# A change to a kernel

A Trainium2 kernel in Tile. Each change is traced through the code before it is run; then its result is given, and at the end why.

## The inputs

From the reference program:

~~~python
D_MODEL = 2048
BATCH = 1
SEQ = 512
DEPTH = 1
DEC_BATCH = 8
DEC_SEQ = 8
PAST_LEN = 1024
PAGE_SIZE = 128
DH_A = 128
H_A = (D_MODEL // 2) // DH_A
H_IDX = 16
D_IDX = 64
TOPK_MAX = 256
Q_BLOCK = 128
DK_B = 128
DV_B = 256
H_B = (D_MODEL // 2) // DV_B
GATE_RANK = 16
GATE_TAU = 16.0
GLA_CHUNK = 64
ROPE_THETA = 10000.0
EPS = 1e-6
NEG_BIG = -1e30
MIX_WIDTH = H_A * DH_A + H_B * DV_B
IN_SPLITS = (H_A * DH_A, H_A * DH_A, H_A * DH_A, H_A * DH_A,
             H_IDX * D_IDX, D_IDX, H_IDX,
             H_B * DK_B, H_B * DK_B, H_B * DV_B, H_B * DV_B, GATE_RANK)
IN_WIDTH = sum(IN_SPLITS)
kernel_name = 'hymba_dsa_gla_step'
_drawn_inputs = setup_inputs
def setup_inputs(seed: int = 0) -> dict:
    key = jax.random.key(seed)
    ks = jax.random.split(key, 16)
    n_pages = PAST_LEN // PAGE_SIZE
    used = DEC_BATCH * n_pages
    n_pool = used + used // 4
    f32 = jnp.float32
    x_prompt = jax.random.normal(ks[0], (BATCH, SEQ, D_MODEL), f32)
    x_sample = jax.random.normal(ks[1], (DEC_BATCH, DEC_SEQ, D_MODEL), f32)
    cache_k = jax.random.normal(ks[2], (DEPTH, n_pool, PAGE_SIZE, H_A, DH_A), f32)
    cache_v = jax.random.normal(ks[3], (DEPTH, n_pool, PAGE_SIZE, H_A, DH_A), f32)
    cache_idx_k = jax.random.normal(ks[4], (DEPTH, n_pool, PAGE_SIZE, D_IDX), f32)
    state_gla = jax.random.normal(ks[5], (DEPTH, DEC_BATCH, H_B, DK_B, DV_B), f32)
    page_table = jax.random.permutation(ks[6], n_pool)[:used].reshape(DEC_BATCH, n_pages).astype(jnp.int32)
    norm_in = 1.0 + 0.02 * jax.random.normal(ks[7], (DEPTH, D_MODEL), f32)
    w_in = jax.random.normal(ks[8], (DEPTH, D_MODEL, IN_WIDTH), f32) * (D_MODEL ** -0.5)
    w_gate_up = jax.random.normal(ks[9], (DEPTH, GATE_RANK, H_B * DK_B), f32) * (GATE_RANK ** -0.5)
    b_gate = 0.1 * jax.random.normal(ks[10], (DEPTH, H_B * DK_B), f32)
    gla_norm = 1.0 + 0.02 * jax.random.normal(ks[11], (DEPTH, DV_B), f32)
    w_out = jax.random.normal(ks[12], (DEPTH, MIX_WIDTH, D_MODEL), f32) * (MIX_WIDTH ** -0.5)
    norm_f = 1.0 + 0.02 * jax.random.normal(ks[13], (D_MODEL,), f32)
    return {'x_prompt': x_prompt, 'x_sample': x_sample, 'cache_k': cache_k, 'cache_v': cache_v,
            'cache_idx_k': cache_idx_k, 'state_gla': state_gla, 'page_table': page_table,
            'norm_in': norm_in, 'w_in': w_in, 'w_gate_up': w_gate_up, 'b_gate': b_gate,
            'gla_norm': gla_norm, 'w_out': w_out, 'norm_f': norm_f}
def setup_inputs(seed=0):
    import zlib
    import numpy as np
    out = dict(_drawn_inputs(seed))
    spreads = {}
    factors = {}
    for name, (base, spread) in spreads.items():
        noise = np.random.default_rng([zlib.crc32(name.encode()), seed]).standard_normal(out[name].shape)
        drawn = base * np.exp(spread * noise) if base else spread * noise
        out[name] = __import__('jax').numpy.asarray(drawn.astype(out[name].dtype))
    for name, factor in factors.items():
        out[name] = (out[name] * factor).astype(out[name].dtype)
    return out
~~~

## The kernel

This version passes the check below. Parts that the changes do not touch are left out, as marked.

~~~python
import math
from contextlib import ExitStack
import numpy as np
import concourse.bass as bass
import concourse.tile as tile
from concourse import mybir
F32 = mybir.dt.float32
F32R = mybir.dt.float32r
BF16 = mybir.dt.bfloat16
U8 = mybir.dt.uint8
I32 = mybir.dt.int32
AF = mybir.ActivationFunctionType
ALU = mybir.AluOpType
AX = mybir.AxisListType
PSUM = bass.MemoryType.PSUM
P = 128
D = 2048
NK = D // P
TP = 512
TS = 64
T = TP + TS
HT = T // 2
NB = 8
DT = 8
HA = 8
DH = 128
HI = 16
DI = 64
HB = 4
DV = 256
NPAGE = 8
PAST = 1024
EPS = 1e-6
NEG = -1e30
LOW = -3e38
SCALE = DH ** -0.5
LEVELS = (64, 32, 16, 8, 4, 2, 1)
COL = dict(qa=0, ka=1024, va=2048, ga=3072, qi=4096, ki=5120, wi=5184, qb=5200, kb=5712, vb=6224, gb=7248, ab=8272)
def block_columns():
# ... lines 40 to 52 left out
    for i in range(8):
        blocks.append(list(range(COL["gb"] + 128 * i, COL["gb"] + 128 * (i + 1))))
    return blocks
BLOCKS = block_columns()
NBLK = len(BLOCKS)
def shape_constants():
    f = np.float32
    pos = np.concatenate([np.arange(TP), np.tile(PAST + np.arange(DT), NB)]).astype(f)
    def tables(half):
        inv = np.power(f(10000.0), (-np.arange(half, dtype=f) / f(half))).astype(f)
        ang = (pos[None, :] * inv[:, None]).astype(f)
        c, s = np.cos(ang).astype(f), np.sin(ang).astype(f)
        return np.concatenate([c, c], 0), np.concatenate([-s, s], 0)
    c128, s128 = tables(64)
    c64, s64 = tables(32)
# ... lines 68 to 93 left out
    lm = []
    for b in LEVELS[2:]:
        lm.append((s_ // (2 * b) == t_ // (2 * b)) & (s_ % (2 * b) < b) & (t_ % (2 * b) >= b))
    lm.append(s_ == t_)
    lm = np.stack(lm, 1).astype(np.float32)
    return {k: np.ascontiguousarray(v, dtype=np.float32) for k, v in parts.items()}, lm
def build(tc, I, O):
    nc = tc.nc
    ve, se, pe, po_, sy = nc.vector, nc.scalar, nc.tensor, nc.gpsimd, nc.sync
    NPOOL = I["ck"].shape[0]
    WOFF = 400
    KVB = 3
    def pool(name, bufs=1, side="left", **kw):
        st = ExitStack()
        p = st.enter_context(tc.tile_pool(name=name, bufs=bufs, side=side, reuse_waits="tile", **kw))
        return p, st
    def v2(ap):
        return ap.rearrange("p (j t) -> p j t", j=2)
    cp, cp_s = pool("const")
    xp, xp_s = pool("x", 16)
    wp, wp_s = pool("w", 3)
    ev, ev_s = pool("ev", 1)
    pg, pg_s = pool("pg", 2, space=PSUM)
    pm, pm_s = pool("pm", 3, space=PSUM)
    def cload(name, rows, cols, eng=sy, pl=cp):
        t = pl.tile([P, cols], F32, name="c_" + name)
        eng.dma_start(t[:rows], I["k_" + name][:rows])
        return t
    paged = []
    def page_dma(dst, src, ix, n):
        with ExitStack() as st:
            if len(paged) >= 3:
                st.enter_context(tc.issue_after(paged[-3]))
            _, v = nc.values_load_multi_w_load_instructions(
                ptab[0:1, ix : ix + n], engines=[mybir.EngineType.SP], min_val=0, max_val=NPOOL - 1,
                skip_runtime_bounds_check_because="page_table holds page numbers of the pool",
            )
            for j in range(n):
                d = sy.dma_start(dst(j), src(bass.ds(v[j], 1)))
        paged.append(d.ins if hasattr(d, "ins") else d)
    eps = cp.tile([P, 1], F32, name="eps")
    ve.memset(eps, EPS)
    se.activation(eps, eps, AF.Copy)
    gn_in = cp.tile([P, NK], F32, name="gn_in")
# ... lines 138 to 142 left out
    def wload(src, extra=None):
        with tc.high_priority(offset=WOFF):
            raw = wp.tile([P, 1024], F32, name="w_raw", tag="w_raw", bufs=2)
            sy.dma_start(raw, src)
            hi = (extra or wp).tile([P, 1024], F32R, name="w_hi", tag="w_hi")
            se.copy(hi, raw)
            lo = (extra or wp).tile([P, 1024], F32R, name="w_lo", tag="w_lo")
            lo_eng[0].tensor_tensor(out=lo, in0=raw, in1=hi.bitcast(F32), op=ALU.subtract)
        return hi, lo
    xraw = []
    ssum = [p0.tile([P, T], F32, name=f"ssum{i}") for i in range(2)]
    first_w = {}
    def first_piece(b, k):
        pl = p0 if b else wp
        if k % 8 == 0:
            raw = pl.tile([P, 1024], F32, name="w_raw", tag="w_raw", bufs=2)
            hi = pl.tile([P, 1024], F32R, name="w_hi", tag="w_hi", bufs=2 if b else 3)
            lo = pl.tile([P, 1024], F32R, name="w_lo", tag="w_lo", bufs=2 if b else 3)
            first_w[b, k // 8] = raw, hi, lo
        raw, hi, lo = first_w[b, k // 8]
        c = slice(P * (k % 8), P * (k % 8) + 2 * P)
        sy.dma_start(raw[:, c], I["w"][b, :, k : k + 2, :])
        se.copy(hi[:, c], raw[:, c])
        ve.tensor_tensor(out=lo[:, c], in0=raw[:, c], in1=hi[:, c].bitcast(F32), op=ALU.subtract)
    def split_x(k):
        xk = p0.tile([P, T], F32, name=f"xr{k}")
        sy.dma_start(xk, I["xT"][:, k : k + 1, :])
        if k % 2 == 0:
            for b in range(2):
                first_piece(b, k)
        h = xp.tile([P, T], F32R, name="xh", tag="xh")
        se.activation(h, xk, AF.Copy, scale=gn_in[:, k : k + 1])
        l = xp.tile([P, T], F32R, name="xl", tag="xl")
        ve.scalar_tensor_tensor(out=l, in0=xk, scalar=gn_in[:, k : k + 1], in1=h.bitcast(F32), op0=ALU.mult, op1=ALU.subtract)
        xh.append(h)
        xl.append(l)
        a = k % 2
        q = ssum[a] if k < 2 else ev.tile([P, T], F32, name="sq", tag=f"e{a}", bufs=2)
        if a:
            po_.tensor_tensor(out=q, in0=xk, in1=xk, op=ALU.mult)
        else:
            se.activation(q, xk, AF.Square)
        if k >= 2:
            (ve, po_)[a].tensor_tensor(out=ssum[a], in0=ssum[a], in1=q, op=ALU.add)
    def kmm(ps, k, hi, lo):
        wh = hi[:, (k % 8) * P : (k % 8 + 1) * P]
        wl = lo[:, (k % 8) * P : (k % 8 + 1) * P]
        for n, (wt, xt) in enumerate(((wh, xh[k]), (wl, xh[k]), (wh, xl[k]))):
            for j in range(2):
                pe.matmul(
                    ps[:, j, :HT], wt, xt[:, j * HT : (j + 1) * HT],
                    start=(k == 0 and n == 0), stop=(k == NK - 1 and n == 2),
                )
    def gemm(b):
        ps = pg.tile([P, 2, 512], F32, name="ps_g", tag="ps_g")
        for half in range(2):
            hi, lo = wload(I["w"][b, :, 8 * half : 8 * half + 8, :])
            for k in range(8 * half, 8 * half + 8):
                kmm(ps, k, hi, lo)
        return ps[:, :, :HT]
    def mm1(name):
        return pm.tile([P, 512], F32, name=name, tag="pm")
    psf = [pg.tile([P, 2, 512], F32, name="ps_g", tag="ps_g") for _ in range(2)]
    for k in range(NK):
        split_x(k)
        for b in range(2):
            _, hi, lo = first_w[b, k // 8]
            kmm(psf[b], k, hi, lo)
    pr0 = []
    for b in range(2):
        t = sm.tile([P, T], F32, name=f"raw{b}", tag=("vaS", "gaS")[b])
        (se.copy if b == 0 else ve.tensor_copy)(v2(t), psf[b][:, :, :HT])
        pr0.append(v2(t))
    ps0 = pr0[0]
    ones = p0.tile([P, P], F32, name="ones")
    ve.memset(ones, 1.0)
    ident = cload("ident", P, P)
    ve.tensor_tensor(out=ssum[0], in0=ssum[0], in1=ssum[1], op=ALU.add)
    rstd = cp.tile([P, T], F32, name="rstd")
    for j in range(2):
# ... lines 223 to 228 left out
    sel32 = p0.tile([P, 256], F32, name="sel32")
    sy.dma_start(sel32, I["k_sel"])
    selw = cp.tile([P, 256], BF16, name="selw")
    po_.tensor_copy(selw, sel32)
    lm = cp.tile([P, 6, 32], U8, name="lm")
    lm32 = p0.tile([P, 6, 32], F32, name="lm32")
# ... lines 235 to 237 left out
    gnorm = cp.tile([P, 2], F32, name="gnorm")
    sy.dma_start(gnorm, I["gla_norm"])
    bgate = cp.tile([P, HB], F32, name="bgate")
    sy.dma_start(bgate, I["b_gate"])
    ptab = cp.tile([1, NB * NPAGE], I32, name="ptab")
    sy.dma_start(ptab, I["page_table"])
    p0_s.close()
    abS = cp.tile([P, T], F32R, name="abS")
    boff = [None, 0, 256, 640]
    biasS = cp.tile([P, PAST + TS], BF16, name="biasS")
    dr = ExitStack()
    dp = dr.enter_context(tc.tile_pool(name="spill", bufs=1, space=bass.MemoryType.DRAM))
    spill_a = [dp.tile([P, TP], F32, name=f"sa{h}") for h in range(HA)]
    spill_o = [dp.tile([P, T], F32, name=f"so{h}") for h in range(HA)]
    qaS = sm.tile([P, HA, TS], F32, name="qaS")
    kaS = sm.tile([P, HA, TS], F32, name="kaS")
    vaS = sm.tile([TS, HA * DH], F32, name="vaS", tag="vaS")
    gaS = sm.tile([P, HA, TS], F32, name="gaS", tag="gaS")
# ... lines 256 to 266 left out
    kiT = ev.tile([DI, T], F32, name="kiT", tag="e1", bufs=2)
    t2 = ev.tile([P, T], F32, name="ev_sw", tag="e0", bufs=2)
# ... lines 269 to 274 left out
    ab = ev.tile([P, T], F32, name="ab", tag="e0", bufs=2)
# ... lines 276 to 278 left out
    wiT = ev.tile([16, T], F32, name="wiT", tag="e1", bufs=2)
    ve.scalar_tensor_tensor(out=v2(wiT), in0=ps0[96:112], scalar=1.0 / 32.0, in1=v2(rstd[96:112]), op0=ALU.mult, op1=ALU.mult)
    kih = pa.tile([P, T], F32R, name="kih")
    kil = pa.tile([P, T], F32R, name="kil")
# ... lines 283 to 288 left out
    wtok = pa.tile([P, 48], F32, name="wtok")
# ... lines 290 to 292 left out
    wall = pa.tile([P, NB, 32], F32, name="wall")
# ... lines 294 to 300 left out
    qiS = pa.tile([P, NB, HI, DT], F32R, name="qiS")
    sc = [None] + [pb.tile([P, P * (i + 1)], F32, name=f"sc{i}") for i in range(1, 4)]
    def idx_block(blk):
        ps = gemm(1 + blk) if blk else pr0[1]
        sw = ev.tile([P, T], F32, name="ev_sw", tag="e0", bufs=2)
# ... lines 306 to 308 left out
        t1 = ev.tile([P, T], F32, name="ev_t1", tag="e1", bufs=2)
# ... lines 310 to 312 left out
        for e in range(2):
# ... lines 314 to 316 left out
            qs = pa.tile([P, 448], F32R, name="qis", bufs=2)
# ... lines 318 to 325 left out
            for i in range(1, 4):
                n = P * (i + 1)
                pq = mm1("pq")
                qc = slice(P * (i - 1), P * i)
                pe.matmul(pq[:, :n], qs[:, qc], kih[:, :n], start=True, stop=False)
                pe.matmul(pq[:, :n], qs[r, qc], kil[r, :n], start=False, stop=True)
                rl = pa.tile([P, 512], F32, name="rl", bufs=4)
                se.activation(rl[:, :n], pq[:, :n], AF.Relu)
# ... lines 334 to 343 left out
    sS = pb.tile([P, PAST + DT], F32, name="sS")
    def sample_scores():
        lq = [qiS[:, b].rearrange("p h t -> p (h t)") for b in range(NB)]
        for half in range(2):
            acc = mm1("pacc")
            for grp in range(2):
                rls = []
                for m in range(4):
                    b = 2 * m + grp
                    hr = slice(64 * (m % 2), 64 * (m % 2) + 64)
                    if m % 2 == 0:
                        kc = pa.tile([P, 512], F32, name="kc", bufs=2)
                        kcl = pa.tile([P, 512], F32R, name="kcl")
                    raw = kc[hr]
                    page_dma(lambda j: raw[:, P * j : P * (j + 1)], lambda r: I["cidx"][r].rearrange("o d s -> (o d) s"), b * NPAGE + 4 * half, 4)
                    kch = pa.tile([P, 512], F32R, name="kch", bufs=2)
                    for r0 in (0, 64):
                        se.copy(kch[r0 : r0 + 64], raw)
                    ve.tensor_tensor(out=kcl[hr], in0=raw, in1=kch[hr].bitcast(F32), op=ALU.subtract)
                    pq = mm1("pq")
                    pe.matmul(pq, lq[b], kch, start=True, stop=False)
                    pe.matmul(pq, lq[b][hr], kcl[hr], start=False, stop=True)
                    rl = pa.tile([P, 512], F32, name="rl", bufs=4)
                    se.activation(rl, pq, AF.Relu)
                    rls.append(rl)
                for m in range(4):
                    pe.matmul(acc[32 * m : 32 * m + 32], wall[:, 2 * m + grp, :], rls[m], start=(grp == 0), stop=(grp == 1), tile_position=(0, 32 * m))
            se.copy(sS[:, 512 * half : 512 * half + 512], acc)
            yield
        rl = pa.tile([P, 512], F32, name="rl", bufs=4)
        for o in range(2):
            hr = slice(64 * o, 64 * o + 64)
            pq = mm1("pq")
            for j in range(4):
                b = 4 * (j // 2) + 2 * o + j % 2
                c = slice(TP + DT * b, TP + DT * b + DT)
                pe.matmul(pq[:, DT * j : DT * j + DT], lq[b], kih[:, c], start=True, stop=False)
                pe.matmul(pq[:, DT * j : DT * j + DT], lq[b][hr], kil[hr, c], start=False, stop=True)
            se.activation(
                rl[:, :TS].rearrange("p (q o c) -> p q o c", q=2, o=2)[:, :, o], pq[:, : 4 * DT].rearrange("p (q c) -> p q c", q=2), AF.Relu
            )
        acc = mm1("pacc")
        for grp in range(2):
            for m in range(4):
                b = 2 * m + grp
                pe.matmul(acc[32 * m : 32 * m + 32, :DT], wall[:, b, :], rl[:, DT * b : DT * b + DT], start=(grp == 0), stop=(grp == 1), tile_position=(0, 32 * m))
        ve.tensor_tensor(out=sS[:, PAST:], in0=acc[:, :DT], in1=c8, op=ALU.add)
        yield
    def topk(score, kk, work):
        src = score
        for r in range(kk // 8):
            m8 = pb.tile([P, 8], F32, name="m8", bufs=4)
            ve.max(out=m8, in_=src)
            ve.match_replace(out=work, in_to_replace=m8, in_values=src, imm_value=LOW)
            src = work
            yield
    def topk_prompt():
        for i in range(1, 4):
            n = P * (i + 1)
            wk = pb.tile([P, PAST + DT], F32, name="wk", tag="wk")[:, :n]
            yield from topk(sc[i], 128, wk)
            ve.tensor_tensor(out=wk, in0=sc[i], in1=wk, op=ALU.is_gt)
            ve.tensor_scalar(out=biasP[:, boff[i] : boff[i] + n], in0=wk, scalar1=-1.0, scalar2=-NEG, op0=ALU.add, op1=ALU.mult)
    def topk_sample():
        wkS = pb.tile([P, PAST + DT], F32, name="wk", tag="wk")
        yield from topk(sS, 256, wkS)
        ve.tensor_tensor(out=wkS, in0=sS, in1=wkS, op=ALU.is_gt)
        ve.tensor_scalar(out=wkS, in0=wkS, scalar1=-1.0, scalar2=-NEG, op0=ALU.add, op1=ALU.mult)
        ve.tensor_copy(biasS[:, :PAST], wkS[:, :PAST])
        ve.tensor_tensor(
            out=biasS[:, PAST:].rearrange("p (b s) -> p b s", b=NB), in0=own.rearrange("p (b s) -> p b s", b=NB),
            in1=wkS[:, PAST:].unsqueeze(1).to_broadcast([P, NB, DT]), op=ALU.min,
        )
        yield
    def pump(gen, n):
        for _ in range(n):
            if next(gen, "end") == "end":
                return
    pd, pd_s = pool("pd", 1)
    biasP = pd.tile([P, 1152], BF16, name="biasP")
# ... lines 424 to 429 left out
    def rope128(ps):
        sw = ev.tile([P, T], F32, name="ev_sw", tag="e0", bufs=2)
        for q2 in range(2):
            d2 = 1 - q2
            se.copy(v2(sw[64 * d2 : 64 * d2 + 64]), ps[64 * q2 : 64 * q2 + 64])
        t1 = ev.tile([P, T], F32, name="ev_t1", tag="e1", bufs=2)
        ve.tensor_tensor(out=v2(t1), in0=ps, in1=v2(C128), op=ALU.mult)
        po_.tensor_tensor(out=sw, in0=sw, in1=S128, op=ALU.mult)
        ve.tensor_tensor(out=t1, in0=t1, in1=sw, op=ALU.add)
        return t1
    def head_q(h):
        r = rope128(gemm(9 + 4 * h))
        po_.tensor_copy(qaS[:, h, :], r[:, TP:T])
        qh = pd.tile([P, TP], F32R, name="qh", bufs=2)
        ql = pd.tile([P, TP], F32R, name="ql", bufs=2)
        se.copy(qh, r[:, :TP])
        ve.tensor_tensor(out=ql, in0=r[:, :TP], in1=qh.bitcast(F32), op=ALU.subtract)
        return qh, ql
    def head_k(h):
        r = rope128(gemm(10 + 4 * h))
        sy.dma_start(O["kT"][h], r)
        po_.tensor_copy(kaS[:, h, :], r[:, TP:T])
        kh = pd.tile([P, TP], F32R, name="kh", bufs=2)
        kl = pd.tile([P, TP], F32R, name="kl", bufs=2)
        se.copy(kh, r[:, :TP])
        ve.tensor_tensor(out=kl, in0=r[:, :TP], in1=kh.bitcast(F32), op=ALU.subtract)
        return kh, kl
    def head_v(h):
        ps = gemm(11 + 4 * h)
        vT = ev.tile([P, T], F32, name="ev_v", tag="e1", bufs=2)
# ... lines 460 to 464 left out
        vh = px["p"].tile([P, 512], F32R, name="vh")
        vl = px["p"].tile([P, 512], F32R, name="vl")
# ... lines 467 to 470 left out
        se.copy(vaS[:, P * h : P * (h + 1)], pt[:TS, :P])
        return vh, vl
    def head_g(h):
        ps = gemm(12 + 4 * h)
        g1 = px["p"].tile([P, T], F32, name="ga")
        ve.tensor_tensor(out=v2(g1), in0=ps, in1=rs2, op=ALU.mult)
        se.activation(g1, g1, AF.Silu)
        po_.tensor_copy(gaS[:, h, :], g1[:, TP:T])
        return g1
    def head_scores(h, q, k):
        qh, ql = q
        kh, kl = k
        Pi = []
        for i in range(4):
            n = P * (i + 1)
            pq = mm1("pq")
            qc = slice(P * i, P * (i + 1))
            pe.matmul(pq[:, :n], qh[:, qc], kh[:, :n], start=True, stop=False)
            pe.matmul(pq[:, :n], ql[:, qc], kh[:, :n], start=False, stop=False)
            pe.matmul(pq[:, :n], qh[:, qc], kl[:, :n], start=False, stop=True)
            p_ = px["p"].tile([P, n], F32, name=f"p{i}")
            bias = tri if i == 0 else biasP[:, boff[i] : boff[i] + n]
            ve.tensor_tensor(out=p_, in0=pq[:, :n], in1=bias, op=ALU.add)
            mx = px["p"].tile([P, 2], F32, name="mx", bufs=4)
# ... lines 495 to 499 left out
            Pi.append(p_)
        return Pi
    def head_out(h, Pi, v, g1):
        vh, vl = v
        pv = mm1("pv")
        for j in range(4):
# ... lines 506 to 509 left out
            th = px["p"].tile([P, 512], F32R, name="th", bufs=2)
            tl = px["p"].tile([P, 512], F32R, name="tl", bufs=2)
            se.copy(th[:, :n], pt[:, :n])
            ve.tensor_tensor(out=tl[:, :n], in0=pt[:, :n], in1=th[:, :n].bitcast(F32), op=ALU.subtract)
            vc = slice(P * j, P * (j + 1))
            pe.matmul(pv[:, P * j :], vh[:, vc], th[:, :n], start=(j == 0), stop=False)
            pe.matmul(pv[:, P * j :], vl[:, vc], th[:, :n], start=False, stop=False)
            pe.matmul(pv[:, P * j :], vh[:, vc], tl[:, :n], start=False, stop=(j == 3))
        ve.tensor_tensor(out=g1[:, :TP], in0=pv, in1=g1[:, :TP], op=ALU.mult)
        sy.dma_start(spill_a[h], g1[:, :TP])
    def head(h, bg, n):
        q = head_q(h)
        pump(bg, n)
        k = head_k(h)
        pump(bg, n)
        if h == 0:
            for _ in first:
# ... lines 527 to 531 left out
        v = head_v(h)
        pump(bg, n)
        if h == 0:
            Pi = head_scores(h, q, k)
        g1 = head_g(h)
        pump(bg, n)
        head_out(h, Pi, v, g1)
    mixS = sm.tile([P, HA, TS], F32, name="mixS")
    def unit(un, w, hg):
        qz = ev.tile([P, 4, 4, 32], F32, name="qz", tag="e0", bufs=2)
        po_.memset(qz, 0.0)
        for g in range(4):
            src = qaS[:, 4 * hg + g, 32 * w : 32 * w + 32].rearrange("p (b t) -> p b t", t=DT)
            dst = qz[:, g].rearrange("p b t -> p (b t)")
            dst = bass.AP(tensor=dst.tensor, offset=dst.offset, ap=[dst.ap[0], [40, 4], [1, DT]])
            po_.tensor_copy(dst, src)
        pr = un.tile([P, PAST + TS], F32, name="pr")
        mx = un.tile([P, 8], F32, name="mxs", bufs=2)
        lsel = selw[:, P * w : P * (w + 1)]
        for half in range(2):
            S = pm.tile([P, 512], F32, name="pS", tag="pu", bufs=1)
            pe.matmul(S, lsel, biasS[:, 512 * half : 512 * half + 512], start=True, stop=False)
            for bb in range(4):
                b = 4 * w + bb
                for qt in range(2):
                    kt = un.tile([P, 2, 512], F32, name="kt", tag="kv", bufs=KVB)
                    page_dma(lambda j: kt[:, j, :], lambda r: I["ck"][r, hg].rearrange("o d c -> (o d) c"), b * NPAGE + 4 * half + 2 * qt, 2)
                    kv = kt.rearrange("p j (g s) -> p j g s", g=4)
                    for g in range(4):
                        gp = slice(32 * g, 32 * g + 32)
                        pe.matmul(S[gp, 256 * qt : 256 * qt + 256], qz[:, g, bb, :], kv[:, :, g, :], start=False, stop=(bb == 3 and qt == 1), tile_position=(0, 32 * g))
            se.copy(pr[:, 512 * half : 512 * half + 512], S)
            ve.reduce_max(out=mx[:, half : half + 1], in_=pr[:, 512 * half : 512 * half + 512], axis=AX.X)
            yield
        S = pm.tile([P, 512], F32, name="pS", tag="pu", bufs=1)
        pe.matmul(S[:, :TS], lsel, biasS[:, PAST:], start=True, stop=False)
        for g in range(4):
            gp = slice(32 * g, 32 * g + 32)
            pe.matmul(S[gp, :TS], qaS[:, 4 * hg + g, 32 * w : 32 * w + 32], kaS[:, 4 * hg + g, :], start=False, stop=True, tile_position=(0, 32 * g))
        se.copy(pr[:, PAST:], S[:, :TS])
        ve.reduce_max(out=mx[:, 2:3], in_=pr[:, PAST:], axis=AX.X)
        ve.reduce_max(out=mx[:, 3:4], in_=mx[:, 0:3], axis=AX.X)
# ... lines 574 to 576 left out
        prT = un.tile([P, 9, P], F32, name="prT")
        for c in range(3):
            pt = mm1("pt")
            if c < 2:
                for j in range(4):
                    pe.transpose(pt[:, P * j : P * (j + 1)], pr[:, 512 * c + P * j : 512 * c + P * (j + 1)], ident)
                se.copy(prT[:, 4 * c : 4 * c + 4, :], pt.rearrange("p (j r) -> p j r", j=4))
            else:
                pe.transpose(pt[:TS, :P], pr[:, PAST:], ident)
                se.copy(prT[:TS, 8, :], pt[:TS, :P])
        yield
        pO = pm.tile([P, 512], F32, name="pOs", tag="pu", bufs=1)
        for bb in range(4):
            b = 4 * w + bb
            for qt in range(4):
                vt = un.tile([P, 2, 512], F32, name="vt", tag="kv", bufs=KVB)
                page_dma(lambda j: vt[:, j, :], lambda r: I["cv"][r, :, 512 * hg : 512 * hg + 512].rearrange("o s c -> (o s) c"), b * NPAGE + 2 * qt, 2)
                for j in range(2):
                    for g in range(4):
                        gp = slice(32 * g, 32 * g + 32)
                        pe.matmul(
                            pO[gp, P * bb : P * (bb + 1)], prT[:, 2 * qt + j, gp], vt[:, j, P * g : P * (g + 1)],
                            start=(qt == 0 and j == 0), stop=False, tile_position=(0, 32 * g),
                        )
            for g in range(4):
                gp = slice(32 * g, 32 * g + 32)
                h = 4 * hg + g
                pe.matmul(pO[gp, P * bb : P * (bb + 1)], prT[:TS, 8, gp], vaS[:, P * h : P * (h + 1)], start=False, stop=True, tile_position=(0, 32 * g))
            if bb == 1:
                yield
        ob = ev.tile([P, 512], F32, name="ob", tag="e0", bufs=2)
        se.activation(ob, pO, AF.Copy, scale=mx[:, 7:8])
        pt = mm1("pt")
        for bb in range(4):
            pe.transpose(pt[:, P * bb : P * (bb + 1)], ob[:, P * bb : P * (bb + 1)], ident)
        src = bass.AP(tensor=pt.tensor, offset=pt.offset, ap=[pt.ap[0], [32, 4], [P + DT, 4], [1, DT]])
        sl = (slice(None), slice(4 * hg, 4 * hg + 4), slice(32 * w, 32 * w + 32))
        ve.tensor_tensor(
            out=mixS[sl].rearrange("p g (b t) -> p g b t", t=DT), in0=src,
# ... lines 616 to 618 left out
    def chain(*gens):
        for g in gens:
            yield from g
# ... lines 622 to 632 left out
    pb_s.close()
    un, un_s = pool("unit", 1, side="right")
    us = chain(unit(un, 0, 0), unit(un, 1, 0))
    for h in range(4, HA):
        pump(us, 1)
        head(h, us, 0)
        pump(us, 1)
    for _ in us:
        pass
    px["s"].close()
    pd_s.close()
    us = chain(unit(un, 0, 1), unit(un, 1, 1))
    gl, gl_s = pool("gla", 1)
    reset = gl.tile([P, T], F32, name="reset")
    po_.memset(reset, 1.0)
    po_.memset(reset[:, 0:TP].rearrange("p (i t) -> p i t", t=P)[:, :, 0:1], 0.0)
    po_.memset(reset[:, TP:T].rearrange("p (i t) -> p i t", t=DT)[:, :, 0:1], 0.0)
    Qb = gl.tile([P, NB, 32], F32, name="Qb")
    po_.memset(Qb, 0.0)
    G = 1.0 / 16.0
    wg = gl.tile([P, TP], F32, name="wg", tag="lv_d", bufs=2)
    sy.dma_start(wg[64:], I["w_gate_up"])
    wgh = gl.tile([P, TP], F32R, name="wgh", tag="lv_d", bufs=2)
    se.copy(wgh[64:], wg[64:])
    ve.tensor_tensor(out=wg[64:], in0=wg[64:], in1=wgh[64:].bitcast(F32), op=ALU.subtract)
    msk = bm[:, 4:6]
    ve.tensor_scalar(out=wg[64:], in0=wg[64:], scalar1=msk[64:, 1:2], scalar2=None, op0=ALU.mult)
    wgS = gl.tile([P, TP], F32R, name="wgS")
    ve.scalar_tensor_tensor(out=wgS[64:], in0=wgh[64:].bitcast(F32), scalar=msk[64:, 0:1], in1=wg[64:], op0=ALU.mult, op1=ALU.add)
    att = gl.tile([P, 4, P], F32, name="att")
    po_.memset(att, 0.0)
    attS = gl.tile([TS, P], F32, name="attS")
    po_.memset(attS, 0.0)
    def log_decay(h):
        e_ = gl.tile([P, T], F32, name="ld_e", tag="lv_d", bufs=2)
        mn = gl.tile([P, T], F32, name="ld_m", tag="lv_d", bufs=2)
        for j in range(2):
            sl = slice(j * HT, (j + 1) * HT)
            z = mm1("ps_z")[:, :HT]
            pe.matmul(z, wgS[64:, P * h : P * (h + 1)], abS[64:, sl], start=True, stop=True)
            se.activation(e_[:, sl], z, AF.Abs, bias=bgate[:, h : h + 1])
            ve.tensor_scalar(out=mn[:, sl], in0=z, scalar1=bgate[:, h : h + 1], scalar2=0.0, op0=ALU.add, op1=ALU.min)
        se.activation(e_, e_, AF.Exp, scale=-1.0)
        se.activation(e_, e_, AF.Ln, bias=1.0)
        ve.tensor_tensor(out=mn, in0=mn, in1=e_, op=ALU.subtract)
        cum = gl.tile([P, T], F32, name="cum", bufs=2)
        ve.tensor_tensor_scan(out=cum, data0=reset, data1=mn, initial=0.0, op0=ALU.mult, op1=ALU.add)
        return cum
    cum_next = log_decay(0)
    for h in range(HB):
        cum = cum_next
        b0 = 41 + 4 * h
        ps = gemm(b0)
        qT = gl.tile([P, T], F32, name="qT")
        ve.scalar_tensor_tensor(out=v2(qT), in0=ps, scalar=float(P ** -0.5), in1=rs2, op0=ALU.mult, op1=ALU.mult)
        ps = gemm(b0 + 1)
        kT = gl.tile([P, T], F32, name="kT")
        ve.tensor_tensor(out=v2(kT), in0=ps, in1=rs2, op=ALU.mult)
        pump(us, 1)
        cP = cum[:, :TP].rearrange("p (i t) -> p i t", t=P)
        cS = cum[:, TP:T].rearrange("p (i t) -> p i t", t=DT)
        attD = gl.tile([P, 5, 32], F32, name="attD")
        po_.memset(attD, 0.0)
        for lv, B in enumerate(LEVELS + (0,)):
            n = T if B <= 4 else TP
            if B:
                d = gl.tile([P, T], F32, name="lv_d", tag="lv_d", bufs=2)
                half = lambda x: x[:, :n].rearrange("p (m two b) -> p m two b", two=2, b=B)
                cv, dv = half(cum), half(d)
                ref = cv[:, :, 0, B - 1 : B].to_broadcast([P, n // (2 * B), B])
                po_.tensor_tensor(out=dv[:, :, 1, :], in0=cv[:, :, 1, :], in1=ref, op=ALU.subtract)
                po_.tensor_tensor(out=dv[:, :, 0, :], in0=ref, in1=cv[:, :, 0, :], op=ALU.subtract)
                se.activation(d[:, :n], d[:, :n], AF.Exp, scale=G)
                ve.tensor_tensor(out=dv[:, :, 0, :], in0=dv[:, :, 0, :], in1=half(kT)[:, :, 0, :], op=ALU.mult)
                ve.tensor_tensor(out=dv[:, :, 1, :], in0=dv[:, :, 1, :], in1=half(qT)[:, :, 1, :], op=ALU.mult)
                kd, qd = d, d
            else:
                kd, qd = kT, qT
            pl = mm1("pl")
            if B >= 32:
                for i in range(4):
                    for r0 in range(0, P, 2 * B):
                        s0, t0 = P * i + r0, P * i + r0 + B
                        pe.matmul(pl[r0 : r0 + B, B * i : B * i + B], kd[:, s0 : s0 + B], qd[:, t0 : t0 + B], start=True, stop=True, tile_position=(0, r0))
                for r0 in range(0, P, 2 * B):
                    se.copy(att[r0 : r0 + B, :, r0 + B : r0 + 2 * B], pl[r0 : r0 + B, : 4 * B].rearrange("p (i t) -> p i t", i=4))
                continue
            for g in range(4):
                for i in range(4 if n == TP or g > 1 else 5):
                    c = slice(P * i + 32 * g, P * i + 32 * g + 32)
                    pe.matmul(pl[32 * g : 32 * g + 32, 32 * i : 32 * i + 32], kd[:, c], qd[:, c], start=True, stop=True, tile_position=(0, 32 * g))
            ve.copy_predicated(attD[:, :4, :], lm[:, lv - 2, :].unsqueeze(1).to_broadcast([P, 4, 32]), pl[:, :P].rearrange("p (i t) -> p i t", i=4))
            if n == T:
# ... lines 726 to 730 left out
            r = slice(32 * w, 32 * w + 32)
            po_.tensor_copy(
                attS.rearrange("p (w j c) -> p w j c", w=2, j=2)[r, w, :, 0:16], attD[r, 4, :].rearrange("p (j c) -> p j c", j=2)
            )
        eC = ev.tile([P, T], F32, name="ev_ec", tag="e0", bufs=2)
        se.activation(eC, cum, AF.Exp, scale=G)
        eL = gl.tile([P, 12], F32, name="eL", bufs=2)
        po_.tensor_copy(eL[:, 0:4].unsqueeze(2), eC[:, :TP].rearrange("p (i t) -> p i t", t=P)[:, :, P - 1 : P])
        po_.tensor_copy(eL[:, 4:12].unsqueeze(2), eC[:, TP:T].rearrange("p (i t) -> p i t", t=DT)[:, :, DT - 1 : DT])
        qE = gl.tile([P, T], F32, name="qE", tag="lv_q")
        ve.tensor_mul(qE, qT, eC)
        kD = gl.tile([P, T], F32, name="kD", tag="lv_k")
        po_.tensor_tensor(out=kD[:, :TP].rearrange("p (i t) -> p i t", t=P), in0=cP[:, :, P - 1 : P].to_broadcast([P, 4, P]), in1=cP, op=ALU.subtract)
        po_.tensor_tensor(out=kD[:, TP:T].rearrange("p (i t) -> p i t", t=DT), in0=cS[:, :, DT - 1 : DT].to_broadcast([P, NB, DT]), in1=cS, op=ALU.subtract)
        se.activation(kD, kD, AF.Exp, scale=G)
        po_.tensor_tensor(out=kD, in0=kT, in1=kD, op=ALU.mult)
        pt = mm1("pt")
        for i in range(4):
            pe.transpose(pt[:, P * i : P * (i + 1)], kD[:, P * i : P * (i + 1)], ident)
        kDt = gl.tile([P, 4, P], F32, name="kDt")
        se.copy(kDt, pt.rearrange("p (i d) -> p i d", i=4))
        pt = mm1("pt")
        pe.transpose(pt[:TS, :P], kD[:, TP:T], ident)
        kDs = gl.tile([TS, P], F32, name="kDs")
        se.copy(kDs, pt[:TS, :P])
        ks = [gl.tile([96, P], F32R, name=f"ks{w}") for w in range(2)]
        for w in range(2):
            r = slice(32 * w, 32 * w + 32)
            lo_r, hi_r = ((32, 0), (0, 32))[w]
            se.copy(ks[w][hi_r : hi_r + 32], kDs[r])
            se.copy(ks[w][64:96], kDs[r])
            ve.tensor_tensor(out=ks[w][lo_r : lo_r + 32], in0=kDs[r], in1=ks[w][r].bitcast(F32), op=ALU.subtract)
        Qd = bass.AP(tensor=Qb.tensor, offset=Qb.offset, ap=[Qb.ap[0], [64, 4], [32 + DT, 2], [1, DT]])
        po_.tensor_copy(Qd, qE[:, TP:T].rearrange("p (m e t) -> p m e t", e=2, t=DT))
        vtok = gl.tile([P, 4, DV], F32, name="vtok")
        vS = gl.tile([TS, DV], F32, name="vSg")
        for half in range(2):
            ps = gemm(b0 + 2 + half)
            vT = ev.tile([P, T], F32, name="ev_v", tag="e1", bufs=2)
            ve.tensor_tensor(out=v2(vT), in0=ps, in1=rs2, op=ALU.mult)
            pt = mm1("pt")
            for i in range(4):
                pe.transpose(pt[:, P * i : P * (i + 1)], vT[:, P * i : P * (i + 1)], ident)
            se.copy(vtok[:, :, P * half : P * (half + 1)], pt.rearrange("p (i d) -> p i d", i=4))
            pt = mm1("pt")
            pe.transpose(pt[:TS, :P], vT[:, TP:T], ident)
            se.copy(vS[:, P * half : P * (half + 1)], pt[:TS, :P])
        vs = [gl.tile([96, DV], F32R, name=f"vs{w}") for w in range(2)]
        for w in range(2):
            r = slice(32 * w, 32 * w + 32)
            for r0 in (0, 32):
                se.copy(vs[w][r0 : r0 + 32], vS[r])
            ve.tensor_tensor(out=vs[w][64:96], in0=vS[r], in1=vs[w][r].bitcast(F32), op=ALU.subtract)
        pump(us, 2)
        if h + 1 < HB:
            cum_next = log_decay(h + 1)
        osb = gl.tile([P, 5, DV], F32, name="osb")
        ss = gl.tile([P, 5], F32, name="ss", bufs=2)
        S = None
        for i in range(4):
            tsl = slice(P * i, P * (i + 1))
            pO = mm1("pO")
            if S is not None:
                pe.matmul(pO[:, :DV], qE[:, tsl], S, start=True, stop=False)
            pe.matmul(pO[:, :DV], att[:, i, :], vtok[:, i, :], start=(S is None), stop=True)
            se.copy(osb[:, i, :], pO[:, :DV])
            jk = ev.tile([P, DV], F32, name="jk", tag="e1", bufs=2)
            se.activation(jk, pO[:, :DV], AF.Square, accum_out=ss[:, i : i + 1])
            pU = mm1("pUg")
            pe.matmul(pU[:, :DV], kDt[:, i, :], vtok[:, i, :], start=True, stop=True)
            Sn = gl.tile([P, DV], F32, name="Sst", bufs=2)
# ... lines 802 to 805 left out
            S = Sn
        sy.dma_start(O["sp"][h], S)
        pO = mm1("pO")
        pe.matmul(pO[:, :DV], attS, vS, start=True, stop=False)
        for e in range(2):
            st = gl.tile([P, 4, DV], F32, name="st", bufs=2)
            sview = lambda x: x[h].rearrange("p (m e) v -> p m e v", e=2)[:, :, e, :]
            sy.dma_start(st, sview(I["state"]))
            for m in range(4):
                mp_ = slice(32 * m, 32 * m + 32)
                pe.matmul(pO[mp_, :DV], Qb[:, 2 * m + e, :], st[:, m, :], start=False, stop=(e == 1), tile_position=(0, 32 * m))
            for m in range(4):
                b = 2 * m + e
                pU = mm1("pUg")
                Kb = gl.tile([96, P], F32R, name="Kb", bufs=2)
# ... lines 821 to 823 left out
            sy.dma_start(sview(O["ss"]), st)
        se.copy(osb[:, 4, :], pO[:, :DV])
        jk = ev.tile([P, DV], F32, name="jk", tag="e1", bufs=2)
        se.activation(jk, pO[:, :DV], AF.Square, accum_out=ss[:, 4:5])
        se.activation(ss, ss, AF.Sqrt, bias=eps, scale=1.0 / DV)
        ve.reciprocal(out=ss, in_=ss)
        for i in range(5):
            ve.tensor_scalar(out=osb[:, i, :], in0=osb[:, i, :], scalar1=ss[:, i : i + 1], scalar2=None, op0=ALU.mult)
        for half in range(2):
            o_t = ev.tile([P, T], F32, name="oT", tag="e0", bufs=2)
            pt = mm1("pt")
            for i in range(4):
                pe.transpose(pt[:, P * i : P * (i + 1)], osb[:, i, P * half : P * (half + 1)], ident)
            se.activation(o_t[:, :TP], pt, AF.Copy, scale=gnorm[:, half : half + 1])
            pt = mm1("pt")
            pe.transpose(pt[:, :P], osb[:, 4, P * half : P * (half + 1)], ident)
            se.activation(
                o_t[:, TP:T].rearrange("p (m c) -> p m c", m=4), pt[:, :P].rearrange("p (m c) -> p m c", m=4)[:, :, 0:16],
                AF.Copy, scale=gnorm[:, half : half + 1],
            )
            sy.dma_start(spill_o[2 * h + half], o_t)
        pump(us, 1)
    for _ in us:
        pass
    un_s.close()
    mg, mg_s = pool("mixg", 1, side="right")
    og = []
    for i in range(8):
        ps = gemm(57 + i)
        g1 = mg.tile([P, T], F32, name=f"og{i}")
        ve.tensor_tensor(out=v2(g1), in0=ps, in1=rs2, op=ALU.mult)
        se.activation(g1, g1, AF.Silu)
        og.append(g1)
# ... lines 857 to 859 left out
    py, py_s = pool("py", 8, space=PSUM)
    mp, mp_s = pool("ms", 1)
    mh, ml, ms = [], [], []
    for k in range(NK):
        if k < 8:
            src = ev.tile([P, TP], F32, name="ma", tag=f"e{k % 2}", bufs=2)
            sy.dma_start(src, spill_a[k])
            smp = mixS[:, k, :]
        else:
            src = og[k - 8]
            o_t = ev.tile([P, T], F32, name="ma", tag=f"e{k % 2}", bufs=2)
# ... lines 871 to 873 left out
        h = xp.tile([P, T], F32R, name="mh", tag="xh")
        se.copy(h[:, :TP], src[:, :TP])
        l = xp.tile([P, T], F32R, name="ml", tag="xl")
        ve.tensor_tensor(out=l[:, :TP], in0=src[:, :TP], in1=h[:, :TP].bitcast(F32), op=ALU.subtract)
        s = mp.tile([P, P], F32R, name=f"ms{k}")
# ... lines 879 to 885 left out
    y = [fp.tile([P, D], F32, name=f"y{i}") for i in range(5)]
    ysq = fp.tile([P, 5, 5], F32, name="ysq")
    nfb = fp.tile([P, D], F32, name="nfb")
    sy.dma_start(nfb, I["norm_f"].to_broadcast([P, D]))
    yr = fp.tile([P, 5], F32, name="yr")
    def omm(acc, i, k, wh, wl):
        if i < 4:
            tsl = slice(P * i, P * (i + 1))
            pe.matmul(acc, mh[k][:, tsl], wh, start=(k == 0), stop=False)
            pe.matmul(acc, mh[k][:, tsl], wl, start=False, stop=False)
            pe.matmul(acc, ml[k][:, tsl], wh, start=False, stop=(k == NK - 1))
        else:
            pe.matmul(acc, ms[k], wh, start=(k == 0), stop=False)
            pe.matmul(acc, ms[k], wl, start=False, stop=(k == NK - 1))
    def evac(acc, i, c0, n, q):
        cs = slice(c0, c0 + n)
        r = P if i < 4 else TS
        xr = fp.tile([P, 512], F32, name="xres", bufs=2)
# ... lines 904 to 909 left out
        jk = ev.tile([P, 512], F32, name="yjk", tag="e1", bufs=2)
        se.activation(jk[:r, :n], y[i][:r, cs], AF.Square, accum_out=ysq[:r, i, q : q + 1])
        po_.tensor_tensor(out=y[i][:r, cs], in0=y[i][:r, cs], in1=nfb[:r, cs], op=ALU.mult)
    CH = [(0, 512), (512, 512), (1024, 512), (1536, 256), (1792, 256)]
    for q, (c0, n) in enumerate(CH):
# ... lines 915 to 917 left out
        if not last:
            accs = [py.tile([P, 512], F32, name="acc", tag="acc") for _ in range(5)]
        ws = []
        for k2 in range(NK // nk):
            src = I["wo"][c0 // 256 - 6, :, nk * k2 : nk * k2 + nk, :] if n == 256 else I["wo2"][c0 // 512, :, nk * k2 : nk * k2 + nk, :]
            hi, lo = wload(src, fp if last and k2 == 3 else None)
            for kk in range(nk):
                ws.append((hi[:, n * kk : n * (kk + 1)], lo[:, n * kk : n * (kk + 1)]))
# ... lines 926 to 928 left out
        for i in range(5):
            if last:
                accs[i] = py.tile([P, 512], F32, name="acc", tag="acc")
# ... lines 932 to 953 left out
OUTS = {
# ... lines 955 to 957 left out
def host_inputs(a):
# ... lines 959 to 963 left out
    ins = {
# ... lines 965 to 975 left out
        "page_table": c(a["page_table"].reshape(1, -1).astype(np.int32)),
        "ck": c(a["cache_k"][0].reshape(-1, P, 2, 4, DH).transpose(0, 2, 4, 3, 1).reshape(-1, 2, DH, 4 * P)),
        "cv": c(a["cache_v"][0].reshape(-1, P, HA * DH)),
        "cidx": c(a["cache_idx_k"][0].transpose(0, 2, 1)),
        "state": c(a["state_gla"][0].transpose(1, 2, 0, 3)),
# ... lines 981 to 984 left out
    ins["k_lm"] = lm
    return ins
def host_outputs(r):
    kT, vT = r["kT"], r["vT"]
    return (
        r["yp"].reshape(1, TP, D),
        r["ys"].reshape(NB, DT, D),
# ... lines 992 to 1000 left out
def kernel(**inputs):
    import concourse.bacc as bacc
    from concourse.bass_utils import run_bass_kernel_spmd
    ins = host_inputs({k: np.asarray(v) for k, v in inputs.items()})
    nc = bacc.Bacc("TRN2", target_bir_lowering=False, num_devices=1)
    I = {k: nc.dram_tensor("in_" + k, v.shape, mybir.dt.from_np(v.dtype), kind="ExternalInput").ap() for k, v in ins.items()}
    O = {k: nc.dram_tensor("out_" + k, s, F32, kind="ExternalOutput").ap() for k, s in OUTS.items()}
    with tile.TileContext(nc, schedule_with_timeline_sim=True) as tc:
        build(tc, I, O)
    r = run_bass_kernel_spmd(nc, [{"in_" + k: v for k, v in ins.items()}], core_ids=[0])
    return host_outputs({k: r.results[0]["out_" + k] for k in OUTS})
~~~

## The check

Each version is built for the chip and then run in the instruction-level simulator with its race detector on. The run must end, and the outputs must be finite and agree with the reference within bounds. A version can fail by a data race, a semaphore race, a deadlock, NaN or inf, wrong values, a read of memory that it has not written, or a refusal by the build. The simulator fills memory that was never written with NaN and refuses most reads of bytes that still belong to an earlier tile. Tile gives a tile its slot at its first write; tiles of one tag take their slots in the order in which the code first writes them, while other ready work may be reordered; a deadlock over slots is found when the kernel is built. The race detector takes semaphore waits and drains, with what follows from them, as order. Queue order serves between TensorE's matmuls and transposes, except in the row-tile case below; on another engine it does not order a compute instruction's write after an earlier compute instruction's read, whatever the distance. It also counts as data races, when nothing orders them, two engines on one PSUM bank and 32-partition quadrant, reads included; two matmuls from different row tiles of one tiling mode into one bank and quadrant; and two Pool instructions in which different Q7 cores both read or both write the same 16 partitions, the cores being counted from each operand's start partition. A wait on an engine's compute instruction covers its earlier compute instructions. Most reads of SBUF or PSUM bytes last written under another tensor's name are refused, padding included.

## Change 1, to the kernel above

~~~diff
--- before.py
+++ after.py
@@ -102,7 +102,7 @@
     ve, se, pe, po_, sy = nc.vector, nc.scalar, nc.tensor, nc.gpsimd, nc.sync
     NPOOL = I["ck"].shape[0]
     WOFF = 400
-    KVB = 3
+    KVB, NPT = 2, 4
     def pool(name, bufs=1, side="left", **kw):
         st = ExitStack()
         p = st.enter_context(tc.tile_pool(name=name, bufs=bufs, side=side, reuse_waits="tile", **kw))
@@ -176,6 +176,8 @@
         ve.scalar_tensor_tensor(out=l, in0=xk, scalar=gn_in[:, k : k + 1], in1=h.bitcast(F32), op0=ALU.mult, op1=ALU.subtract)
         xh.append(h)
         xl.append(l)
+        return xk
+    def square_x(k, xk):
         a = k % 2
         q = ssum[a] if k < 2 else ev.tile([P, T], F32, name="sq", tag=f"e{a}", bufs=2)
         if a:
@@ -204,10 +206,11 @@
         return pm.tile([P, 512], F32, name=name, tag="pm")
     psf = [pg.tile([P, 2, 512], F32, name="ps_g", tag="ps_g") for _ in range(2)]
     for k in range(NK):
-        split_x(k)
+        xk = split_x(k)
         for b in range(2):
             _, hi, lo = first_w[b, k // 8]
             kmm(psf[b], k, hi, lo)
+        square_x(k, xk)
     pr0 = []
     for b in range(2):
         t = sm.tile([P, T], F32, name=f"raw{b}", tag=("vaS", "gaS")[b])
@@ -553,13 +556,13 @@
             pe.matmul(S, lsel, biasS[:, 512 * half : 512 * half + 512], start=True, stop=False)
             for bb in range(4):
                 b = 4 * w + bb
-                for qt in range(2):
-                    kt = un.tile([P, 2, 512], F32, name="kt", tag="kv", bufs=KVB)
-                    page_dma(lambda j: kt[:, j, :], lambda r: I["ck"][r, hg].rearrange("o d c -> (o d) c"), b * NPAGE + 4 * half + 2 * qt, 2)
+                for qt in range(4 // NPT):
+                    kt = un.tile([P, NPT, 512], F32, name="kt", tag="kv", bufs=KVB)
+                    page_dma(lambda j: kt[:, j, :], lambda r: I["ck"][r, hg].rearrange("o d c -> (o d) c"), b * NPAGE + 4 * half + NPT * qt, NPT)
                     kv = kt.rearrange("p j (g s) -> p j g s", g=4)
                     for g in range(4):
                         gp = slice(32 * g, 32 * g + 32)
-                        pe.matmul(S[gp, 256 * qt : 256 * qt + 256], qz[:, g, bb, :], kv[:, :, g, :], start=False, stop=(bb == 3 and qt == 1), tile_position=(0, 32 * g))
+                        pe.matmul(S[gp, P * NPT * qt : P * NPT * (qt + 1)], qz[:, g, bb, :], kv[:, :, g, :], start=False, stop=(bb == 3 and qt == 4 // NPT - 1), tile_position=(0, 32 * g))
             se.copy(pr[:, 512 * half : 512 * half + 512], S)
             ve.reduce_max(out=mx[:, half : half + 1], in_=pr[:, 512 * half : 512 * half + 512], axis=AX.X)
             yield
@@ -588,14 +591,14 @@
         pO = pm.tile([P, 512], F32, name="pOs", tag="pu", bufs=1)
         for bb in range(4):
             b = 4 * w + bb
-            for qt in range(4):
-                vt = un.tile([P, 2, 512], F32, name="vt", tag="kv", bufs=KVB)
-                page_dma(lambda j: vt[:, j, :], lambda r: I["cv"][r, :, 512 * hg : 512 * hg + 512].rearrange("o s c -> (o s) c"), b * NPAGE + 2 * qt, 2)
-                for j in range(2):
+            for qt in range(8 // NPT):
+                vt = un.tile([P, NPT, 512], F32, name="vt", tag="kv", bufs=KVB)
+                page_dma(lambda j: vt[:, j, :], lambda r: I["cv"][r, :, 512 * hg : 512 * hg + 512].rearrange("o s c -> (o s) c"), b * NPAGE + NPT * qt, NPT)
+                for j in range(NPT):
                     for g in range(4):
                         gp = slice(32 * g, 32 * g + 32)
                         pe.matmul(
-                            pO[gp, P * bb : P * (bb + 1)], prT[:, 2 * qt + j, gp], vt[:, j, P * g : P * (g + 1)],
+                            pO[gp, P * bb : P * (bb + 1)], prT[:, NPT * qt + j, gp], vt[:, j, P * g : P * (g + 1)],
                             start=(qt == 0 and j == 0), stop=False, tile_position=(0, 32 * g),
                         )
             for g in range(4):
~~~

### Trace

1. Hunks, in order.
 - `KVB, NPT = 2, 4`: slots of tag "kv" go from 3 to 2; pages per tile become a name, 4.
 - `split_x` now ends at `return xk`; the rest becomes `square_x(k, xk)`, touching `ssum`, tags e0/e1 and `xk`.
 - The k loop calls `square_x` after the two `kmm` calls.
 - K side of `unit`: `kt` becomes [P, 4, 512], one trip of `qt`, four pages per `page_dma`, matmul output 512 columns wide.
 - V side of `unit`: `vt` becomes [P, 4, 512], two trips of `qt`, index `NPT * qt + j` into `prT`.

2. `square_x`. Is `xk` still its own tile? It is `p0.tile(..., name=f"xr{k}")`, one name per k, returned and passed on, so trip k reads `xr{k}`. k=0: a=0, `q = ssum[0]`, written by `se.activation(q, xk, AF.Square)`. k=1: `po_` writes `ssum[1]`. k=2: `sq` under e0, then `ve` adds into `ssum[0]`. k=15: `sq` under e1, `po_` adds into `ssum[1]`. The reader `ve.tensor_tensor(out=ssum[0], in0=ssum[0], in1=ssum[1])` still stands after the loop. Each ssum is written before it is read.

3. Does the moved call alter the order of tags or strand a wait? `kmm` allocates nothing, and `split_x` takes xh, xl, w_* and xr only. So the e0/e1 order is unchanged, and Tile derives waits from accesses. On ScalarE the neighbour of the Square becomes the next trip's copy; they share only reads. Closed.

4. K side addresses. w=0, bb=0, half=0: b=0, `ix` = 0, n=4, so `ptab[0:1, 0:4]`. Middle, w=1, bb=0, half=1: b=4, `ix` = 36, pages 36 to 39. Last, w=1, bb=3, half=1: b=7, `ix` = 60, pages 60 to 63 of 64. `dst(j)` covers j = 0..3 of [P, 4, 512], so each quarter is written before the matmul. The lambdas capture `kt` but are called inside `page_dma` in the same trip.

5. K side matmul: is the operand legal? `kv` is [P, 4, 4, 128]; `kv[:, :, g, :]` is [128, 4, 128], which is 512 moving columns. The output is `S[gp, 0 : 512]`, 2 KiB fp32, one bank. The Trainium skill's TensorE page allows 128×512 moving for all dtypes, and its PSUM page allows 512 fp32 in one bank. The bank was opened over all four quadrants by `pe.matmul(S, lsel, ..., start=True)`, and later ones have `start=False`, so they add. `stop` needs bb=3 and qt = 4 // 4 - 1 = 0, met once per g. Tiles (0, 32g) are column tiles in one row tile.

6. V side. qt=0: pages b*8+0..3, `prT` 0..3. qt=1: pages b*8+4..7, `prT` 4..7. All eight blocks are taken once, and `prT[:TS, 8]` is added after them. `start` is true only at qt=0, j=0. It clears the quadrant's bits over the whole bank, but earlier bb groups in that quadrant have ended with their `stop=True` matmul. Values hold.

7. Does a page load of four run out of registers or deadlock? `sample_scores` already loads 4 with the same `issue_after(paged[-3])`, so the concurrency per call is one the code already has. With two slots, the third tile waits for the first's matmuls; those need `qz`, `biasS` or `prT`, none of which is produced by a later page load. `vt` tiles do not outlive their trip. No cycle shows.

8. Space: the "kv" tag. Before: 3 × 2 × 512 × 4 = 12288 B per partition. After: 2 × 4 × 512 × 4 = 16384 B, so +4096 B. Does that fit while `un` and `gl` are open together, up to `un_s.close()`? The sum, in bytes, over printed tiles:
 - x: xh and xl, 16 × 2304 each: 73728.
 - w: raw 2 × 4096, hi and lo 3 × 4096 each: 32768.
 - ev: e0 and e1, 2 × 2304 each: 9216.
 - sm: qaS 2048, kaS 2048, vaS 4096, gaS 2304 (its tag also held raw1), mixS 2048: 12544.
 - un after: kv 16384, pr 4352, mxs 64, prT 4608: 25408.

9. The gla pool: reset 2304, Qb 1024, lv_d 4608, wgS 2048, att 2048, attS 512 (12544 so far); cum 4608, qT and kT 4608, attD 640, eL 96, lv_q and lv_k 4608 (27104); kDt 2048, kDs 512, ks 1024, vtok 4096, vSg 1024, vs 2048 (37856); osb 5120, ss 40, Sst 2048, st 8192, Kb 1024: 54280.

10. The const pool, printed tiles plus `ident` (used in this phase, loaded by `cload` whose default pool is `cp`): eps 4, gn_in 64, rstd 2304, selw 512, lm 192, gnorm 8, bgate 16, ptab 256, abS 2304, biasS 2176, ident 512: 8348.

11. Total after: 73728 + 32768 + 9216 + 12544 + 25408 + 54280 + 8348 = 216292. Before: 212196. The Trainium skill's SBUF page gives 224 KiB active less 16 KiB descriptor scratch, about 208 KiB, which is 212992. The old version sits 796 B below that; the new one sits 3300 B above. Padding and unseen tiles only add. All these pools are open at once: `gl` is opened while `us` still runs on `un`, x and w feed `gemm`, and sm holds `mixS`. Where the pool `sm` is opened and closed is not printed, but `mixS` is read in the final merge.

12. Cross-check of the limit: the old sum just under 212992 agrees with a passing build, so the reading of the pools is not contradicted. The page's figure is approximate, and the remaining doubt is whether the builder reserves exactly 16 KiB here.

13. Weighing. Indices, PSUM flags, ordering and the moved squares all close. The space sum does not: the wider "kv" tiles take 4096 B more in a phase with about 0.8 KiB to spare. That is met at build time, before any run. The forecast is that the build refuses the kernel for lack of SBUF space when `un` and `gl` are both open.

Verdict before the run: the build refuses it (chance of passing: 27 in 100).

### Result

The version was refused by the build.

~~~text
ValueError: Not enough space for pool "gla" with 53.0625 kb per partition, max_allocated=0 in MemoryType.SB. There was 49.53125 kb per partition left
  Pool allocated at kernel.py:108
  line 1012, in kernel: build(tc, I, O)
  line 956, in build: cp_s.close()
~~~

## Trying a fix

Steps 8 to 11 found it: "gla" asks 53.0625 kb with 49.53125 left, 3616 B short, set off by `KVB, NPT = 2, 4`. A repair must free that; `st` in "gla" gives 4096 B at `bufs=1` and leaves four-page loads double-buffered.

~~~diff
--- before.py
+++ after.py
@@ -812,5 +812,5 @@
         pe.matmul(pO[:, :DV], attS, vS, start=True, stop=False)
         for e in range(2):
-            st = gl.tile([P, 4, DV], F32, name="st", bufs=2)
+            st = gl.tile([P, 4, DV], F32, name="st", bufs=1)
             sview = lambda x: x[h].rearrange("p (m e) v -> p m e v", e=2)[:, :, e, :]
             sy.dma_start(st, sview(I["state"]))
~~~

The pool "gla" falls from 53.0625 to 49.0625 kb, under 49.53125 by 480 B. The load of the next `st` now waits for the previous `st`'s matmuls, update and store, all earlier in the code, so no cycle arises; `pO` holds one of three pm slots and leaves two for `pU`. The remaining risk is that the wider "kv" tiles overflow beside `pd` and `px`, whose printed tiles are well below "gla", or a fault the refusal hid. Chance of passing: 85 in 100.

The patched version passed the check.

The pass confirms that the space freed by `st` suffices; the patched version was not run on a chip. The patch cures the fault and keeps the whole change. It gives up the overlap of one `st` load with the previous block's update and store. That the block is updated in `st` rests on left-out lines, so the forecast guessed there. The run does not prove the moved squares or the wide matmuls alone.

## Why change 1 failed

Pools open at the same time share one partition's bytes, and the build refuses a pool larger than what the others leave. The rule comes from the allocator's message. `un` stays open beside `gl` because `us` still runs on it up to `un_s.close()`. Before the change, the smaller "kv" slots left 480 B of slack, which protected the same gla tiles.

On a chip. The build refuses this version, so no program exists and nothing reaches a chip.

The trace in hindsight. The forecast was right. Steps 8 to 11 decided it, with the gla sum of step 9 off by padding alone: 54280 against 54336, that is `eL` +32 and `ss` +24.

Step 11, "796 B below", is false: the message implies 54816 − 54336 = 480. Its "3300 B above" is false as well: 54336 − 50720 = 3616. Both came from printed, unpadded tiles, with tiles of unprinted lines left out, and from the page's approximate limit. Step 13's "about 0.8 KiB to spare" repeats the 796 B and is false too: the slack was 480 B, about 0.47 KiB.

Step 3, "they share only reads", is false: the Square of k reads `xr{k}`, and the following ScalarE instruction in code order, the activation into `h`, reads `xr{k+1}` and `gn_in`; nothing is shared. That activation did not become the neighbour either: `kmm` puts nothing on ScalarE, so it followed the Square in code order before the change too.

The message gives the space left for gla, which is what decides; it does not state the size of the reserve that step 12 doubted. The refused version never ran, so its moved squares and wide matmuls were first run in the patched version, which passed with both.

To carry over. When a tile grows in a pool that stays open while another is opened, add up every pool open at that time in bytes, padded as the allocator does. Fewer slots of a larger tile can still cost space.
